# A change to a kernel

A Trainium2 kernel in raw Bass. Each change is traced through the code before it is run; then its result is given, and at the end why.

## The inputs

From the reference program:

~~~python
D_MODEL = 1024
BATCH = 1
SEQ = 512
DEPTH = 2
CHUNK = 64
Q_BLOCK = 128
ATT_HEADS = 8
ATT_HEAD_DIM = 64
ATT_WIDTH = ATT_HEADS * ATT_HEAD_DIM
IDX_HEADS = 8
IDX_HEAD_DIM = 64
TOPK_MAX = 256
POOL_GROUPS = 4
POOL_GROUP_DIM = 64
POOL_WIDTH = POOL_GROUPS * POOL_GROUP_DIM
POOL_WINDOWS = (2, 4, 8, 16)
CONV_WIDTH = 256
CONV_KERNEL = 31
MIX_WIDTH = ATT_WIDTH + POOL_WIDTH + CONV_WIDTH
IN_SIZES = (ATT_WIDTH, ATT_WIDTH, ATT_WIDTH,
            IDX_HEADS * IDX_HEAD_DIM, IDX_HEAD_DIM, IDX_HEADS,
            POOL_WIDTH,
            2 * CONV_WIDTH)
N_IN = sum(IN_SIZES)
N_GROUPS = 4
EXPERTS_PER_GROUP = 4
EXPERT_HIDDEN = 512
TOP_K_EXPERTS = 2
EPS = 1e-6
kernel_name = "hybrid_dsa_pool_conformer_hiermoe"
_drawn_inputs = setup_inputs
def setup_inputs(seed: int = 0) -> dict:
    key = jax.random.key(seed)
    ks = jax.random.split(key, 24)
    f32 = jnp.float32
    n = lambda k, shape: jax.random.normal(k, shape, f32)
    L, D, G, E, H = DEPTH, D_MODEL, N_GROUPS, EXPERTS_PER_GROUP, EXPERT_HIDDEN
    return {
        "x": n(ks[0], (BATCH, SEQ, D)),
        "norm1_g": 1.0 + 0.02 * n(ks[1], (L, D)),
        "w_in": n(ks[2], (L, D, N_IN)) * D ** -0.5,
        "pool_w": n(ks[3], (L, POOL_GROUPS, POOL_GROUP_DIM, POOL_GROUP_DIM)) * POOL_GROUP_DIM ** -0.5,
        "pool_scale": 1.0 + 0.02 * n(ks[4], (L, POOL_WIDTH)),
        "dw_w": n(ks[5], (L, CONV_KERNEL, CONV_WIDTH)) * CONV_KERNEL ** -0.5,
        "dw_b": 0.02 * n(ks[6], (L, CONV_WIDTH)),
        "conv_ln_g": 1.0 + 0.02 * n(ks[7], (L, CONV_WIDTH)),
        "conv_ln_b": 0.02 * n(ks[8], (L, CONV_WIDTH)),
        "pw_w": n(ks[9], (L, CONV_WIDTH, CONV_WIDTH)) * CONV_WIDTH ** -0.5,
        "pw_b": 0.02 * n(ks[10], (L, CONV_WIDTH)),
        "w_out": n(ks[11], (L, MIX_WIDTH, D)) * MIX_WIDTH ** -0.5,
        "norm2_g": 1.0 + 0.02 * n(ks[12], (L, D)),
        "rg_w": n(ks[13], (L, D, G)) * D ** -0.5,
        "rg_b": 0.01 * n(ks[14], (L, G)),
        "re_w": n(ks[15], (L, D, G * E)) * D ** -0.5,
        "re_b": 0.01 * n(ks[16], (L, G * E)),
        "w_gate": n(ks[17], (L, G, E, D, H)) * D ** -0.5,
        "w_up": n(ks[18], (L, G, E, D, H)) * D ** -0.5,
        "w_down": n(ks[19], (L, G, E, H, D)) * H ** -0.5,
        "final_g": 1.0 + 0.02 * n(ks[20], (D,)),
    }
def setup_inputs(seed=0):
    import zlib
    import numpy as np
    out = dict(_drawn_inputs(seed))
    spreads = {}
    factors = {'re_b': 2.879, 'final_g': 2.957}
    for name, (base, spread) in spreads.items():
        noise = np.random.default_rng([zlib.crc32(name.encode()), seed]).standard_normal(out[name].shape)
        drawn = base * np.exp(spread * noise) if base else spread * noise
        out[name] = __import__('jax').numpy.asarray(drawn.astype(out[name].dtype))
    for name, factor in factors.items():
        out[name] = (out[name] * factor).astype(out[name].dtype)
    return out
~~~

## The kernel

This version passes the check below. Parts that the changes do not touch are left out, as marked.

~~~python
from contextlib import ExitStack
import numpy as np
import concourse.bass as bass
from concourse import mybir
F32 = mybir.dt.float32
F32R = mybir.dt.float32r
I32 = mybir.dt.int32
ALU = mybir.AluOpType
ACT = mybir.ActivationFunctionType
AX = mybir.AxisListType.X
P = 128
D = 1024
SEQ = 512
DEPTH = 2
TT = SEQ // P
# ... lines 16 to 22 left out
NG, NE, TOPE = 4, 4, 2
E = NG * NE
HID = 512
EPS = 1e-6
ATT_SCALE = float(HD) ** -0.5
IDX_SCALE = float(HD) ** -0.5 * float(HEADS) ** -0.5
# ... lines 29 to 36 left out
PIECES_MIX = PIECES_IN + 8
PIECES_E = 12
PIECES_L = PIECES_MIX + E * PIECES_E
RAW = 12
SHARE = 4
RING_E = 2 * RAW
DEEP = 16
FIRST = RING_E + DEEP
HOT_AT = 5
RAW_EARLY = 8
FIRST_SLOTS = (*range(RAW_EARLY), *range(RAW, RAW + 6), *range(RAW_EARLY, RAW), *range(RING_E, FIRST), *range(RAW + 6, RING_E))
SPL = 4
G = 32
SG = 2
CAP = SG * G
QC = D // 4
EXTRA = TOPE * SEQ // (CAP + 1)
LAST = 2
STORED = E - LAST
ZERO_ROW = STORED * CAP
SUM_BANK = (2, 4, 6, 0)
Y_BANK = (6, 0)
D_BANK = 0
AHEAD = 4
HI_AHEAD = 1
SUM_FREE = ((2, 3, 4, 5, 6, 7), (0, 1))
TILES = E + EXTRA
OVER_ROW = ZERO_ROW + P
KEYS = [P * (b + 1) for b in range(TT)]
SC_AT = [None, 0, 256, 640]
SCORES = 1152
PAIRS = HEADS // 2
UNITS = TT * PAIRS
FILL = {1: 15, 2: 12, 3: 6, 4: 4, 5: 6}
HEAD_UNITS = TT * HEADS
TAPS_V = 2 * TAPS
TAPS_QI = (6, 3, 3, 0)
TAPS_KI = (6, 6, 6, 6)
TAPS_FRONT = 57
DOTS = [(2 * j + d, b) for j in range(HEADS // 2) for d, b in ((0, 1), (1, 2), (0, 3), (1, 1), (0, 2), (1, 3))]
DOTS_THREES = {3: 6, 5: 1, 7: 1, 9: 2, 11: 1, 13: 1, 15: 2, 17: 1, 19: 1, 21: 2}
DOTS_SPLIT = (3, 11, 19)
OUT_SPLIT = (2, 5, 8, 13)
OUT_ORDER = (4, 5, 6, 7, 0, 1, 2, 3)
TOPK_ROUND_OF = (13, 14, 15)
VECS = TAPS + 5
V_DWB, V_LNG, V_LNB, V_PWB, V_PSC = range(TAPS, TAPS + 5)
C_ID, C_TRI, C_ONE, C_IOTA = 0, 128, 256, 384
C_REV, C_TOK, C_PW, C_PH = 512, 516, 520, 522
# ... lines 86 to 92 stand in the diff
A_HROW = 0
A_QT, A_KT = 0, 2048
A_V = 4096
A_KI = 6144
A_P = A_KI
A_HPAD = 7168
A_ACC = A_HPAD + 2 * 542
A_SQ = A_ACC + 1024
A_U = A_SQ + 1024
A_UT = A_U + 2 * 528
A_SC = A_UT + 2 * 528
A_MB0 = A_SC + SCORES
A_L = A_MB0 + 128
A_PT = A_L + 1024
A_O = A_PT + 1024
A_N = A_O + 512
def trunk(nc, t, out):
    with ExitStack() as ctx:
        def sb(name, shape, dt=F32):
            return ctx.enter_context(nc.sbuf_tensor(name, shape, dt))
        def sem(name):
            return ctx.enter_context(nc.semaphore(name))
        arena = sb("arena", [P, A_N])
        x = sb("x_sb", [P, TT, D])
        with nc.sbuf_tensor("deep", [P, DEEP, 2, 512], F32) as deep:
            pass
        a_hi = sb("a_hi", [P, DC, SEQ], F32R)
        a_lo = sb("a_lo", [P, DC, SEQ], F32R)
        w_hi = sb("w_hi", [P, SPL, 1024], F32R)
        w_lo = sb("w_lo", [P, SPL, 1024], F32R)
        raw = sb("raw", [P, RAW, 1024])
        gain = sb("gain", [P, D])
        cst = sb("cst", [P, C_N])
        pw = sb("pw", [P, 2, CW])
        pbd = sb("pbd", [P, DEPTH, 2, P])
        rw_flat = sb("rw", [P, DEPTH * DC * 20 + RW_COLS - 20])
        rw = rw_flat[:, 0:DEPTH * DC * 20].rearrange("p (l c n) -> p l c n", l=DEPTH, c=DC)
        first_of = sb("first_of", [P, E])
        rb = sb("rb", [P, DEPTH, 20])
        chan = sb("chan", [P, DEPTH, 2, VECS])
        widx = sb("widx", [P, TT, HEADS])
        top8 = sb("top8", [P, 3, 8])
        stat = sb("stat", [P, 2, HEAD_UNITS])
        lnv = sb("lnv", [P, 3, TT])
        rinv = sb("rinv", [P, HEADS])
        nrm = sb("nrm", [P, 4, TT])
        tab = sb("tab", [P, SG, E], I32)
        tab_over = sb("tab_over", [P, EXTRA], I32)
        tabf = sb("tabf", [P, 2 * E])
        warm = sb("warm", [P, 2 + 2 * DEPTH])
        yidx = sb("yidx", [P, 2, TOPE, TT], I32)
        e2k = sb("e2k", [P, TOPE, TT])
        p2k = sb("p2k", [P, TOPE, TT])
        last = sb("last", [P, LAST, TOPE, TT])
# ... lines 147 to 152 stand in the diff
        gates = sb("gates", [P, TOPE, TT])
        ps = ctx.enter_context(nc.psum_tensor("ps", [P, 8, 512], F32))
# ... lines 155 to 160 stand in the diff
                return v.rearrange("p (a n) -> p a n", a=dims[0])
            return v
        hrow = ar(A_HROW, 4096, TT, D)
        qT, kT = ar(A_QT, 2048, 4, SEQ), ar(A_KT, 2048, 4, SEQ)
        qiT, v_sb = ar(A_V, 2048, 4, SEQ), ar(A_V, 2048, 4, SEQ)
        kiT, wT = ar(A_KI, 512), ar(A_KI + 512, 512)
        hpad = ar(A_HPAD, 1084, 2, 542)
        acc = ar(A_ACC, 1024, 2, SEQ)
        sq = ar(A_SQ, 1024, 2, SEQ)
        u = ar(A_U, 1056, 2, 528)
        ut = ar(A_UT, 1056, 2, 528)
        mask = [arena[:, A_MB0:A_MB0 + P]] + [arena[:, A_SC + SC_AT[b]:A_SC + SC_AT[b] + KEYS[b]] for b in range(1, TT)]
        lsb = ar(A_L, 1024, 2, 512)
        probs = [lsb, ar(A_P, 1024, 2, 512)]
        pTs = [ar(A_PT, 1024, 2, 512), gain[:].rearrange("p (a n) -> p a n", a=2)]
        osb = ar(A_O, 512)
        vrows = ar(A_PT, DEPTH * CW, DEPTH, CW)
        pl = hpad[:, :, 30:542]
        xg = gain[:, 0:CAP * 8]
        xT = [ar(A_V + e * CAP * 8, CAP * 8) for e in range(2)]
        actT = [ar(A_V + 2 * CAP * 8, CAP * 4), pw[:].rearrange("p a n -> p (a n)")[:, 0:CAP * 4]]
        slu = ar(A_O, CAP * 4, SG, P)
        ysb = ar(A_L, CAP * 8)
        xg_over, slu_over, act_over = ar(A_V, D), ar(A_V + 1024, HID), ar(A_V + 1536, HID)
# ... lines 185 to 187 left out
        y_hi = [[a_hi[0:CAP, 2 * x + h, :] for h in range(2)] for x in range(LAST)]
        y_lo = [[a_lo[0:CAP, 2 * x + h, :] for h in range(2)] for x in range(LAST)]
        squares = ar(A_SC, D)
        zeros = ar(A_SC, D)
# ... lines 192 to 195 left out
        ident = cst[:, C_ID:C_ID + P]
        ones = cst[:, C_ONE:C_ONE + P]
        tri = cst[:, C_TRI:C_TRI + P]
# ... lines 199 to 206 left out
        R = {}
        for name, dims in (("lg", (TT, 20)), ("gd", (TT, 4)), ("ge", (TT, 4)), ("ei", (TT, 4)), ("t4", (TT, 4)), ("og", (TT, 4)),
# ... lines 209 to 212 left out
                           ("c2", (TOPE, TT)), ("d2", (TOPE, TT)), ("ex", (E,)), ("cum", (E,)), ("base", (E,)), ("oe", (EXTRA,)), ("count", (E,)),
                           ("hot", (TT * TOPE, 2 * E))):
            n = int(np.prod(dims))
# ... lines 216 to 225 left out
        assert EXTRA * E <= 2 * TOPE * TT * E
        R["cmp"] = arena[:, tm_at:tm_at + EXTRA * E].rearrange("p (j e) -> p j e", j=EXTRA)
        assert at <= A_SC + SCORES, at
        head = sb("head", [P, 2, 16])[:]
# ... lines 230 to 244 left out
        y_zero = sem("y_zero")
# ... lines 246 to 253 left out
        rlog_ready, lgt_set, rtok_ready, exp_in, exp_out, route_set, pos_ready, hot_set, tab_ready, tab_set, ovx_set = (
            sem(n) for n in ("rlog_ready", "lgt_set", "rtok_ready", "exp_in", "exp_out", "route_set", "pos_ready", "hot_set",
                             "tab_ready", "tab_set", "ovx_set"))
        tabf_set = sem("tabf_set")
        h2_stored = sem("h2_stored")
        xg_in = [sem(f"xg_in{s}") for s in range(SG)]
        xt_set, silu_set, mul_set, at_set, y_set, y_stored = (
            sem(n) for n in ("xt_set", "silu_set", "mul_set", "at_set", "y_set", "y_stored"))
# ... lines 262 to 266 left out
        class Over:
            def __init__(self, tag):
# ... lines 269 to 278 left out
                self.y_stored = sem(f"y_stored{tag}")
# ... lines 280 to 283 left out
        slot_of, turn, before = [], [], []
        for n in range(DEPTH * PIECES_L):
            k = n % PIECES_L - PIECES_MIX
            if k < 0:
                slot = k % RAW
            elif k < FIRST:
                slot = FIRST_SLOTS[k]
            else:
                slot = (k - FIRST) % RING_E
            same = [k for k in range(n) if slot_of[k] == slot]
            slot_of.append(slot)
# ... lines 295 to 300 left out
        def at_slot(slot, w=1024):
            if slot >= RING_E:
                return deep[:, slot - RING_E]
            if slot >= RAW:
                return side[slot - RAW]
            return raw[:, slot, 0:w].rearrange("p (a n) -> p a n", a=2)
# ... lines 307 to 320 left out
        def load_over(sp, O, n, sources):
# ... lines 322 to 324 left out
            for b, src in enumerate(sources):
                sp.dma_start(dst[G * b:G * b + G], src.rearrange("a p (h n) -> (a p) h n", h=2)).then_inc(O.raw_in, 16)
# ... lines 327 to 373 left out
        def hidden(e, a):
            return ps[:, gu_bank(e):gu_bank(e) + SG, a * P:(a + 1) * P]
# ... lines 376 to 379 left out
        def _(sp):
            for tt in range(TT):
                sp.dma_start(x[:, tt, :], t["x"][0, tt * P:(tt + 1) * P, :]).then_inc(x_in[tt], 16)
            for l in range(DEPTH):
# ... lines 384 to 393 left out
                def load_expert_pieces(first, behind):
                    for k in range(first, behind):
# ... lines 396 to 415 left out
                sp.wait_ge(ovx_set, l + 1)
                load_expert_pieces(DEEP + RAW + SIDE_ROWS, E * PIECES_E)
                extra = sp.value_load(ovx[0:1, EXTRA:EXTRA + 1], min_val=0, max_val=EXTRA)
                with sp.If(extra > 0):
                    sp.wait_ge(w_used, (l + 1) * PIECES_L)
                    for j in range(EXTRA):
                        e = sp.value_load(ovx[0:1, j:j + 1], min_val=0, max_val=E - 1)
                        for c in range(8):
                            load_over(sp, over[l], j * PIECES_E + c,
                                      [t["w_gu"][bass.ds(e + l * E, 1), 4 * (c % 2) + b, G * (c // 2):G * (c // 2) + G, :] for b in range(4)])
                        for d in range(4):
                            load_over(sp, over[l], j * PIECES_E + 8 + d,
                                      [t["w_dn"][bass.ds(e + l * E, 1), b, G * d:G * d + G, :] for b in range(4)])
                    sp.wait_ge(over[l].w_lo_set, EXTRA * PIECES_E)
# ... lines 430 to 434 left out
        def _(pool):
# ... lines 436 to 441 left out
            pool.dma_start(cst[:], t["shape_constants"]).then_inc(cst_in, 16)
            pool.dma_start(vrows[0:TAPS], t["dw_w"].rearrange("l k c -> k l c")).then_inc(chan_in, 16)
            for row, name in ((V_DWB, "dw_b"), (V_LNG, "conv_ln_g"), (V_LNB, "conv_ln_b"), (V_PWB, "pw_b"), (V_PSC, "pool_scale")):
                pool.dma_start(vrows[row:row + 1], t[name].unsqueeze(0)).then_inc(chan_in, 16)
            for v in (hpad[:, :, 0:30], u[:, :, 0:16], ut[:, :, 0:16], pbd[:]):
                g.memset(v, 0.0).then_inc(pads, 1)
            g.memset(mask[0], 0.0).then_inc(pads, 1)
            pool.wait_ge(pads, 6)
            g.memset(arena[0:CHUNK, A_MB0 + CHUNK:A_MB0 + P], MASKED).then_inc(pads, 1)
            pool.wait_ge(ht_lo, DC)
            pool.dma_start(rb[:, :, 0:NG], t["rg_b"].partition_broadcast(P)).then_inc(tiny_in, 16)
            pool.dma_start(rb[:, :, NG:20], t["re_b"].partition_broadcast(P)).then_inc(tiny_in, 16)
            for l in range(DEPTH):
                pool.dma_start(rw[:, l, :, 0:NG], t["rg_w"][l].rearrange("(c p) n -> p c n", p=P),
                               allow_slow_non_contiguous=True).then_inc(tiny_in, 16)
                pool.dma_start(rw[:, l, :, NG:20], t["re_w"][l].rearrange("(c p) n -> p c n", p=P),
                               allow_slow_non_contiguous=True).then_inc(tiny_in, 16)
                for h in range(2):
                    pool.dma_start(pbd[h * 64:(h + 1) * 64, l, :, h * 64:(h + 1) * 64],
                                   t["pool_w"][l, h::2].rearrange("g c d -> c g d")).then_inc(tiny_in, 16)
            for l in range(DEPTH):
                if l:
                    pool.wait_ge(pw_ready, 2 * l)
                    pool.wait_ge(w_used, l * PIECES_L)
                pool.dma_start(pw[:], t["pw_w"][l].rearrange("(c p) n -> p c n", p=P)).then_inc(pw_in, 16)
# ... lines 467 to 474 stand in the diff
                for tt in range(TT):
                    pool.wait_ge(hrow_set, 4 * k + tt + 1)
                    pool.dma_start(h2d[l][tt * P:(tt + 1) * P, :], hrow[:, tt, :]).then_inc(h2_stored, 16)
                pool.wait_ge(tab_set, 2 * l + 1)
                pool.wait_ge(h2_stored, 16 * TT * (l + 1))
                def gather(e, groups):
                    for s in groups:
                        if l or e:
                            pool.wait_ge(xt_set, SG * (E * l + e - 1) + s + 1)
                        pool.indirect_dma_start(xg[:, s * QC:(s + 1) * QC], None, h2q[l],
                                                bass.IndirectOffsetOnAxis(ap=tab[:, s, e:e + 1], axis=0),
# ... lines 486 to 496 stand in the diff
                store(STORED - 2)
                pool.wait_ge(xt_set, SG * E * (l + 1))
# ... lines 499 to 507 stand in the diff
                        if q == LATE_FREE:
                            pool.wait_ge(w_used, (l + 1) * PIECES_L - 8)
                        pool.indirect_dma_start(late_rows[q], None, yd,
                                                bass.IndirectOffsetOnAxis(ap=yidx[:, 0, k, tt:tt + 1], axis=0)).then_inc(yc_in[tt], 16)
                pool.wait_ge(ovx_set, l + 1)
                extra = pool.value_load(ovx[0:1, EXTRA:EXTRA + 1], min_val=0, max_val=EXTRA)
                with pool.If(extra > 0):
                    pool.wait_ge(late_add, TT * TOPE * (l + 1))
                    pool.wait_ge(over[l].tab_step, TABLES)
                    for j in range(EXTRA):
                        if j:
                            pool.wait_ge(over[l].xt_ready, 2 * j)
                        pool.indirect_dma_start(xg_over, None, h2d[l], bass.IndirectOffsetOnAxis(ap=tab_over[:, j:j + 1], axis=0)
                                                ).then_inc(over[l].xg_in, 16)
                        pool.wait_ge(over[l].y_set, 2 * (j + 1))
                        for h in range(2):
                            pool.dma_start(yd[OVER_ROW + j * P:OVER_ROW + (j + 1) * P, h * 512:(h + 1) * 512], y_over[h]).then_inc(over[l].y_stored, 16)
                    pool.wait_ge(over[l].y_stored, 32 * EXTRA)
                    for k in range(TOPE):
                        if k:
                            pool.wait_ge(over[l].xg_in, 16 * (EXTRA + TT))
                        for tt in range(TT):
                            pool.indirect_dma_start(x[:, tt, :], None, yd, bass.IndirectOffsetOnAxis(ap=yidx[:, 1, k, tt:tt + 1], axis=0),
                                                    compute_op=ALU.add).then_inc(over[l].xg_in, 16)
        @block.tensor
        def _(pe):
# ... lines 534 to 594 left out
            def project(l, g, banks, first=0):
                for q in range(first, DC * len(project_cols(g))):
# ... lines 597 to 628 left out
            def router(l):
                pe.wait_ge(lgt_set, 4 * (l + 1))
                for tt in range(TT):
                    mm = T.matmul(ps[:, 4, tt * 32:tt * 32 + 20], lgT[:, tt * P:(tt + 1) * P], cst[:, C_SEL:C_SEL + 20], start=True, stop=True)
# ... lines 633 to 646 left out
                for s in range(SG):
                    for c in range(4):
                        mm = T.matmul(ps[G * c:G * c + G, 5, s * G:(s + 1) * G], ident[:, s * G:(s + 1) * G], tabf[:], start=True, stop=True)
# ... lines 650 to 652 left out
            def over_tables(l):
                pe.wait_ge(over[l].tab_step, HOTS)
                for q in range(TT * TOPE):
                    mm = T.matmul(ps[:, 3, 0:2 * EXTRA], slot_hot[:, q, :], R["hot"][:, q, 0:2 * EXTRA], start=(q == 0), stop=(q == TT * TOPE - 1))
                mm.then_inc(over[l].tab_step, 1)
            def expert_gu(l, e):
                g = E * l + e
                n = gu_piece(l, e)
                def product(b, s):
                    piece = at_slot(slot_of[n + b])
                    rows = xT[e % 2][:, (b * SG + s) * G:(b * SG + s + 1) * G]
                    for c in range(4):
                        o = ps[G * c:G * c + G, gu_bank(e) + s, 0:QC].rearrange("p (a n) -> p a n", a=2)
                        mm = T.matmul(o, rows, piece[:, :, c * P:(c + 1) * P], start=b == 0, stop=b == 7)
                    return mm
                if e == 0:
                    for s in range(SG):
                        pe.wait_ge(xt_set, SG * g + s + 1)
                        for b in range(8):
# ... lines 672 to 674 left out
                            if s == SG - 1:
                                mm.then_inc(w_used, 1)
                    return
                pe.wait_ge(xt_set, SG * (g + 1))
                if e >= 2:
                    pe.wait_ge(mul_set, g)
                for b in range(8):
                    pe.wait_ge(*landed(n + b))
                    for s in range(SG):
                        mm = product(b, s)
                    mm.then_inc(w_used, 1)
            def expert_down(l, e):
# ... lines 687 to 689 left out
                if e == STORED:
                    pe.wait_ge(put_set, LAST * (l + 1))
                elif e:
                    pe.wait_ge(y_set, STORED * l + min(e, STORED))
                for b in range(4):
                    pe.wait_ge(*landed(n + b))
                    piece = at_slot(slot_of[n + b])
                    if e < STORED:
                        for s in range(SG):
                            act = actT[e % 2][:, (b * SG + s) * G:(b * SG + s + 1) * G]
                            for c in range(4):
                                mm = T.matmul(ps[G * c:G * c + G, D_BANK + s, 0:QC], act,
                                              piece[:, c // 2, c % 2 * QC:(c % 2 + 1) * QC],
                                              start=b == 0, stop=b == 3)
                    else:
                        for h in range(2):
                            mm = T.matmul(ps[0:CAP, Y_BANK[e - STORED] + h, :], actT[e % 2][:, b * CAP:(b + 1) * CAP], piece[:, h, :],
# ... lines 707 to 714 left out
            def last_sums(l, x, tt, done=None):
                start, stop = x == 0, x == LAST - 1
                for h in range(2):
# ... lines 718 to 720 left out
                    put = put_last[x][0:CAP, tt * P:(tt + 1) * P]
# ... lines 722 to 762 left out
            def channel_columns():
                pe.wait_ge(chan_in, 16 * 6)
                for l in range(DEPTH):
                    for h in range(2):
                        mm = T.transpose(ps[:, 4, (2 * l + h) * VECS:(2 * l + h + 1) * VECS],
                                         vrows[0:VECS, l, h * P:(h + 1) * P], cst[0:VECS, C_ID:C_ID + VECS])
                mm.then_inc(chan_t, 1)
            pe.wait_ge(dve_step, 1)
            spin(0, 28, zeros[:, 0:P], zeros[:, 0:P])
            pe.wait_ge(cst_in, 16)
            for l in range(DEPTH):
# ... lines 774 to 781 left out
                for tt in range(TT):
                    mm = T.transpose(ps[:, 3, tt * HEADS:(tt + 1) * HEADS], wT[64:72, tt * P:(tt + 1) * P],
                                     cst[64:72, C_ID + 64:C_ID + 72])
# ... lines 785 to 927 left out
                pe.wait_ge(ovx_set, l + 1)
                extra = pe.value_load(ovx[0:1, EXTRA:EXTRA + 1], min_val=0, max_val=EXTRA)
# ... lines 930 to 942 left out
                with pe.If(extra > 0):
                    over_tables(l)
                    pe.wait_ge(over[l].tab_step, TABLES)
                    for j in range(EXTRA):
# ... lines 947 to 950 left out
                    pe.wait_ge(over[l].y_set, 2 * EXTRA)
        @block.scalar
        def _(sc):
# ... lines 954 to 979 left out
                    root(2)
                    square(3)
                else:
                    for tt in range(3):
                        square(tt)
                        root(tt)
                    for q in range(4):
                        norm_copy(k, 0, q)
                    square(3)
                root(3)
            def norm_copy(k, half, q):
                sc.wait_ge(ht_ready, DC * k + 4 * half + q + 1)
                A.copy(hT[q][:, :, half * HALF:(half + 1) * HALF], ps[:, 4 * half + q, :].rearrange("p (a n) -> p a n", a=2)).then_inc(ht_hi, 1)
            def norm_hi(k, chunks):
                for c in chunks:
                    sc.wait_ge(ht_ready, DC * k + c + 1)
                    g = DC * (k // 2) + c
                    A.activation(a_hi[:, c, :], ps[:, c, :], ACT.Copy, scale=gcol[:, g:g + 1]).then_inc(ht_hi, 1)
            def silu(l, e):
                g = E * l + e
                sc.wait_ge(w_used, gu_piece(l, e) + 8)
                if g:
                    sc.wait_ge(at_set, g)
                A.activation(slu, hidden(e, 0), ACT.Silu).then_inc(silu_set, 1)
# ... lines 1004 to 1010 stand in the diff
                    sc.wait_ge(put_ready, LAST * l + x + 1)
                    A.activation(put_last[x], ps[:, 6 + x, :], ACT.Copy).then_inc(put_set, 1)
            def last_y(l, x):
                sc.wait_ge(w_used, down_piece(l, STORED + x) + 4)
                for h in range(2):
                    A.activation(y_hi[x][h], ps[0:CAP, Y_BANK[x] + h, :], ACT.Copy).then_inc(ylast_hi, 1)
            def over_xt(O, j):
                for h in range(2):
                    sc.wait_ge(O.xt_ready, 2 * j + h + 1)
                    A.activation(a_hi[:, 4 * h:4 * h + 4, 0:P], ps[:, 2 + h, :].rearrange("p (q n) -> p q n", q=4),
                                 ACT.Copy).then_inc(O.xt_hi, 1)
            def over_silu(O, j):
                sc.wait_ge(O.w_used, PIECES_E * j + 8)
                A.activation(slu_over, ps[:, 0, :], ACT.Silu).then_inc(O.silu_set, 1)
            def over_at(O, j):
                sc.wait_ge(O.at_ready, j + 1)
                A.activation(a_hi[:, 0:4, P:2 * P], ps[:, 4, :].rearrange("p (q n) -> p q n", q=4), ACT.Copy).then_inc(O.at_hi, 1)
            def over_y(O, j):
                sc.wait_ge(O.w_used, PIECES_E * j + 12)
                if j:
                    sc.wait_ge(O.y_stored, 32 * j)
                A.activation(y_over[0], ps[:, 5, :], ACT.Copy, scale=gslot_over[:, j:j + 1]).then_inc(O.y_set, 1)
            for l in range(DEPTH):
                n0 = l * PIECES_L
# ... lines 1035 to 1165 left out
                sc.wait_ge(ovx_set, l + 1)
                extra = sc.value_load(ovx[0:1, EXTRA:EXTRA + 1], min_val=0, max_val=EXTRA)
# ... lines 1168 to 1171 left out
                with sc.If(extra > 0):
# ... lines 1173 to 1175 left out
                    for j in range(EXTRA):
# ... lines 1177 to 1184 left out
                    sc.wait_ge(O.w_used, EXTRA * PIECES_E)
# ... lines 1186 to 1191 left out
        def _(ve):
            V = nc.vector
            steps = [0]
            def link(ins):
                steps[0] += 1
                ins.then_inc(dve_step, 1)
                ve.wait_ge(dve_step, steps[0])
# ... lines 1199 to 1268 left out
            def last_choice():
                for x in range(LAST):
                    ins = V.tensor_scalar(last[:, x], e2k[:], float(STORED + x), None, ALU.is_equal)
# ... lines 1272 to 1277 left out
            def last_hot(x):
                for tt in range(TT):
                    ins = V.tensor_scalar(hot_last[x][:, tt, :], cst[:, C_IOTA:C_IOTA + P], lslot[:, x, tt:tt + 1], None, ALU.is_equal)
# ... lines 1281 to 1309 left out
            def pooling(l, part):
                table = cst[:, C_PH:C_PH + 32].rearrange("p (m n) -> p m n", m=2)
# ... lines 1312 to 1323 left out
                if part in (4, 5):
                    m = part - 4
                    for r, s in ((slice(0, 64), ut[0:64, m, 16:528]), (slice(64, 128), pl[64:128, m, :])):
                        ins = V.scalar_tensor_tensor(out=ut[r, m, 16:528], in0=s, scalar=cst[r, C_PW + m:C_PW + m + 1],
# ... lines 1328 to 1331 left out
            def route(l):
                def b4(a):
                    return a.unsqueeze(2).to_broadcast([P, TT, 4])
                rev = cst[:, C_REV:C_REV + 4].unsqueeze(1).to_broadcast([P, TT, 4])
# ... lines 1336 to 1343 left out
                def first_of_largest(d, hot):
                    link(V.scalar_tensor_tensor(out=R["t4"], in0=d, scalar=0.0, in1=rev, op0=ALU.is_ge, op1=ALU.mult))
# ... lines 1346 to 1368 left out
                link(V.tensor_tensor(R["tm"], cst[:, C_IOTA:C_IOTA + E].unsqueeze(1).unsqueeze(1).to_broadcast(by_expert),
                                     R["m12"], ALU.mult))
                link(V.tensor_reduce(R["e2"], R["tm"], AX, ALU.add))
                ve.wait_ge(exp_out, 2 * l + 2)
                link(V.tensor_reduce(R["gs"], R["ge"], AX, ALU.add))
                link(V.scalar_tensor_tensor(out=R["den"], in0=R["fe"], scalar=1.0, in1=R["gs"], op0=ALU.add, op1=ALU.mult))
                link(V.reciprocal(gates[:, 0, :], R["den"]))
                link(V.tensor_tensor(gates[:, 1, :], gates[:, 0, :], R["fe"], ALU.mult))
                hot = R["hot"].rearrange("p (k t) n -> p k t n", k=TOPE)
                V.tensor_tensor(hot[:, :, :, 0:E], R["m12"],
                                cst[:, C_BACK:C_BACK + TT].unsqueeze(1).unsqueeze(3).to_broadcast(by_expert), ALU.mult)
                link(V.tensor_tensor(hot[:, :, :, E:2 * E], R["m12"], gates[:].unsqueeze(3).to_broadcast(by_expert), ALU.mult))
                ve.wait_ge(pos_ready, l + 1)
                here = ps[:, 2, 0:TT * E].rearrange("p (t e) -> p t e", t=TT).unsqueeze(1).to_broadcast(by_expert)
                link(V.tensor_tensor(R["tm"], here, R["m12"], ALU.mult))
                link(V.tensor_reduce(R["p2"], R["tm"], AX, ALU.add))
                slots()
                ve.wait_ge(tab_ready, 2 * l + 1)
                V.tensor_copy(tabf[:], ps[:, 3, 0:2 * E]).then_inc(tabf_set, 1)
                V.tensor_copy(R["count"], ps[:, 2, TT * E:(TT + 1) * E])
                ve.wait_ge(tab_ready, 2 * l + 2)
                here = ps[:, 5, 0:SG * 2 * E].rearrange("p (s n) -> p s n", s=SG)
                V.tensor_scalar(tab[:], here[:, :, 0:E], 4.0, cst[:, C_QUAD:C_QUAD + 1], ALU.mult, ALU.add).then_inc(tab_set, 1)
                V.tensor_copy(gslot[:], here[:, :, E:2 * E]).then_inc(tab_set, 1)
            def slots(done=hot_set):
                for k in range(TOPE):
                    for tt in range(TT):
                        V.tensor_scalar(slot_hot[:, TT * k + tt, :], cst[:, C_IOTA:C_IOTA + P], R["p2"][:, k, tt:tt + 1], None,
# ... lines 1397 to 1402 stand in the diff
                V.scalar_tensor_tensor(out=R["b2"], in0=e2k[:], scalar=float(CAP), in1=p2k[:], op0=ALU.mult, op1=ALU.add)
                V.tensor_scalar(R["c2"], e2k[:], float(STORED), None, ALU.is_lt)
                link(V.tensor_tensor_scan(R["cum"], cst[:, C_ONE:C_ONE + E], R["ex"], 0.0, ALU.mult, ALU.add))
                link(V.scalar_tensor_tensor(out=R["c2"], in0=p2k[:], scalar=float(CAP), in1=R["c2"], op0=ALU.is_lt, op1=ALU.mult))
                V.tensor_tensor(first_of[:], R["cum"], R["ex"], ALU.subtract)
                V.tensor_copy(ovx[:, EXTRA:EXTRA + 1], R["cum"][:, E - 1:E])
                link(V.scalar_tensor_tensor(out=R["c2"], in0=R["b2"], scalar=float(-ZERO_ROW), in1=R["c2"], op0=ALU.add, op1=ALU.mult))
                V.tensor_scalar(yidx[:, 0], R["c2"], float(ZERO_ROW), None, ALU.add)
                link(V.tensor_tensor(R["cmp"], R["cum"].unsqueeze(1).to_broadcast([P, EXTRA, E]),
                                     cst[:, C_IOTA:C_IOTA + EXTRA].unsqueeze(2).to_broadcast([P, EXTRA, E]), ALU.is_le))
                link(V.tensor_reduce(R["oe"], R["cmp"], AX, ALU.add))
                V.tensor_scalar(ovx[:, 0:EXTRA], R["oe"], float(E - 1), None, ALU.min).then_inc(ovx_set, 1)
            def over_rows(l):
                by_expert = [P, TOPE, TT, E]
                O = over[l]
                chain = [TT]
                def step(ins):
                    chain[0] += 1
                    ins.then_inc(O.tab_step, 1)
                    ve.wait_ge(O.tab_step, chain[0])
                V.tensor_scalar(R["v2"], p2k[:], float(CAP), None, ALU.is_ge)
                V.tensor_scalar(R["d2"], e2k[:], float(1 - E), None, ALU.add)
                step(V.tensor_tensor(R["m12"], cst[:, C_IOTA:C_IOTA + E].unsqueeze(1).unsqueeze(1).to_broadcast(by_expert),
                                     e2k[:].unsqueeze(3).to_broadcast(by_expert), ALU.is_equal))
                V.tensor_copy(R["c2"], R["v2"])
                step(V.tensor_tensor(R["tb"], first_of[:].unsqueeze(1).unsqueeze(1).to_broadcast(by_expert), R["m12"], ALU.mult))
                step(V.tensor_reduce(R["b2"], R["tb"], AX, ALU.add))
                for q in range(CAP + P, SEQ, P):
                    step(V.scalar_tensor_tensor(out=R["c2"], in0=p2k[:], scalar=float(q), in1=R["c2"], op0=ALU.is_ge, op1=ALU.add))
                step(V.scalar_tensor_tensor(out=p2k[:], in0=R["c2"], scalar=float(-P), in1=p2k[:], op0=ALU.mult, op1=ALU.add))
                V.scalar_tensor_tensor(out=p2k[:], in0=R["v2"], scalar=float(P - CAP), in1=p2k[:], op0=ALU.mult, op1=ALU.add)
# ... lines 1434 to 1437 left out
                V.tensor_scalar(R["d2"], e2k[:], float(E), None, ALU.is_ge)
                step(V.scalar_tensor_tensor(out=R["b2"], in0=e2k[:], scalar=float(P), in1=p2k[:], op0=ALU.mult, op1=ALU.add))
                step(V.scalar_tensor_tensor(out=R["d2"], in0=R["b2"], scalar=float(OVER_ROW - ZERO_ROW - E * P), in1=R["d2"], op0=ALU.add, op1=ALU.mult))
                V.tensor_scalar(yidx[:, 1], R["d2"], float(ZERO_ROW), None, ALU.add)
                for k in range(TOPE):
                    for tt in range(TT):
                        q = TT * k + tt
                        V.tensor_scalar(slot_hot[:, q, :], cst[:, C_IOTA:C_IOTA + P], p2k[:, k, tt:tt + 1], None, ALU.is_equal)
                        for part, value in enumerate((cst[:, C_TOK + tt:C_TOK + tt + 1], gates[:, k, tt:tt + 1])):
                            ins = V.scalar_tensor_tensor(out=R["hot"][:, q, part * EXTRA:(part + 1) * EXTRA],
                                                         in0=cst[:, C_IOTA + E:C_IOTA + TILES], scalar=e2k[:, k, tt:tt + 1],
                                                         in1=value.to_broadcast([P, EXTRA]), op0=ALU.is_equal, op1=ALU.mult)
                ins.then_inc(O.tab_step, 1)
                ve.wait_ge(O.tab_step, PRODUCTS)
                V.tensor_copy(tab_over[:], ps[:, 3, 0:EXTRA])
                V.tensor_copy(gslot_over[:], ps[:, 3, EXTRA:2 * EXTRA]).then_inc(O.tab_step, 1)
            def rows_t(l, e):
# ... lines 1455 to 1457 left out
                there = xT[e % 2].rearrange("p (b s i) -> p s b i", b=8, s=SG)
                for s in range(SG):
                    ve.wait_ge(xg_in[s], 16 * (g + 1))
                    V.transpose(there[:, s], xg[:, s * QC:(s + 1) * QC].rearrange("p (b i) -> p b i", b=8)).then_inc(xt_set, 1)
            def hidden_t(l, e):
                g = E * l + e
                ve.wait_ge(silu_set, g + 1)
                for s in range(SG):
# ... lines 1466 to 1471 left out
                V.transpose(actT[e % 2].rearrange("p (b s i) -> p s b i", b=4, s=SG),
                            slu.rearrange("p s (b i) -> p s b i", b=4)).then_inc(at_set, 1)
            def last_y(l, x):
                for h in range(2):
                    ve.wait_ge(ylast_hi, 2 * LAST * l + 2 * x + h + 1)
                    V.tensor_tensor(y_lo[x][h], ps[0:CAP, Y_BANK[x] + h, :], y_hi[x][h].bitcast(F32), ALU.subtract).then_inc(ylast_lo, 1)
# ... lines 1478 to 1489 left out
            def over_y(O, j):
                ve.wait_ge(O.w_used, PIECES_E * j + 12)
                if j:
                    ve.wait_ge(O.y_stored, 32 * j)
                V.tensor_scalar(y_over[1], ps[:, 6, :], gslot_over[:, j:j + 1], None, ALU.mult).then_inc(O.y_set, 1)
            link(V.memset(zeros, 0.0))
            for l in range(DEPTH):
# ... lines 1497 to 1513 left out
                def glu(m):
                    ve.wait_ge(sig_set, 2 * l + m + 1)
                    V.tensor_tensor(hpad[:, m, 30:542], ps[:, CONV_BANK[m], :], lsb[:, m, :], ALU.mult).then_inc(glu_set, 1)
                    ve.wait_ge(glu_set, 2 * l + m + 1)
                tap = 0
                glu(0)
                for j, ahead in enumerate(TAPS_QI):
                    for k in range(ahead):
                        conv(l, tap)
                        tap += 1
                    if j == PIECES_GROUP - 1:
                        glu(1)
                    lo(ve, n0 + 4 + j)
                if l == 0:
                    ve.wait_ge(tiny_in, 16 * (2 + 4 * DEPTH))
                    V.memset(rw_flat[:, DEPTH * DC * 20:], 0.0).then_inc(rw_split, 1)
                for j, ahead in enumerate(TAPS_KI):
                    for k in range(ahead):
                        conv(l, tap)
                        tap += 1
                    lo(ve, n0 + 8 + j, 2 * GROUPS[G_KI][1])
                while tap < TAPS_FRONT:
                    if tap == TAPS_FRONT - 8:
                        lo(ve, n0 + 12)
                    conv(l, tap)
                    tap += 1
                ve.wait_ge(widx_set, l + 1)
                if l == 0:
                    ve.wait_ge(y_zero, 16 * (1 + EXTRA))
                for v, (h, b) in enumerate(DOTS):
                    ve.wait_ge(relu_set, 24 * l + v + 1)
                    src, w = lsb[:, v % 2, 0:KEYS[b]], widx[:, b, h:h + 1]
                    if v < 3:
                        V.tensor_scalar(mask[b], src, w, None, ALU.mult).then_inc(idx_acc, 1)
                    else:
                        ve.wait_ge(idx_acc, 27 * l + v - 2)
                        V.scalar_tensor_tensor(out=mask[b], in0=src, scalar=w, in1=mask[b],
                                               op0=ALU.mult, op1=ALU.add).then_inc(idx_acc, 1)
                    if v in DOTS_SPLIT:
                        lo(ve, n0 + 13 + DOTS_SPLIT.index(v))
                ve.wait_ge(idx_acc, 27 * l + 24)
                for b in range(1, TT):
                    V.memset(mask[b][0:CHUNK, KEYS[b] - CHUNK:KEYS[b]], NEG_INADM).then_inc(idx_acc, 1)
                ve.wait_ge(idx_acc, 27 * (l + 1))
                def o_lo(b):
                    ve.wait_ge(o_hi_set, TT * l + b + 1)
                    V.tensor_tensor(a_lo[:, 0:4, b * P:(b + 1) * P], osb.rearrange("p (q n) -> p q n", q=4),
                                    a_hi[:, 0:4, b * P:(b + 1) * P].bitcast(F32), ALU.subtract).then_inc(o_lo_set, 1)
                def o_inverse(b):
                    ve.wait_ge(exp_set, HEAD_UNITS * l + HEADS * (b + 1))
                    if b:
                        ve.wait_ge(r_ready, TT * l + b)
                    V.reciprocal(rinv[:], stat[:, 1, HEADS * b:HEADS * (b + 1)]).then_inc(rinv_set, 1)
                def o_scale(b):
                    ve.wait_ge(r_ready, TT * l + b + 1)
                    ve.wait_ge(pv_ready, UNITS * l + PAIRS * (b + 1))
                    link(V.tensor_copy(osb, ps[:, 2, :]))
# ... lines 1571 to 1656 left out
                ve.wait_ge(ovx_set, l + 1)
                extra = ve.value_load(ovx[0:1, EXTRA:EXTRA + 1], min_val=0, max_val=EXTRA)
                with ve.If(extra > 0):
# ... lines 1660 to 1669 left out
                    for j in range(EXTRA):
# ... lines 1671 to 1674 left out
                        over_at(O, j)
                        for k in range(8, 12):
                            over_lo(ve, O, PIECES_E * j + k)
                        over_y(O, j)
                    ve.wait_ge(O.y_set, 2 * EXTRA)
                    V.memset(ps[:].rearrange("p a n -> p (a n)"), 0.0).then_inc(O.y_set, 1)
                    ve.wait_ge(O.y_set, 2 * EXTRA + 1)
                    ve.wait_ge(O.xg_in, 16 * (EXTRA + TT * TOPE))
                with ve.Else():
                    last_y(l, 0)
                    add_late(l, 0)
                    add_late(l, 1)
                    last_y(l, 1)
                    add_late(l, 2)
                    add_late(l, 3)
            norm_rows(2 * DEPTH, lambda tt: add_sum(DEPTH - 1, tt))
_INS = ["x", "norm1_g", "w_in", "pool_w", "pool_scale", "dw_w", "dw_b", "conv_ln_g", "conv_ln_b", "pw_w", "pw_b",
        "w_out", "norm2_g", "rg_w", "rg_b", "re_w", "re_b", "w_gate", "w_up", "w_down", "final_g"]
def shape_constants():
    c = np.zeros((P, C_N), np.float32)
    c[:, C_ID:C_ID + P] = np.eye(P)
    c[:, C_TRI:C_TRI + P] = np.triu(np.ones((P, P)), 1)
    c[:, C_ONE:C_ONE + P] = 1.0
    c[:, C_IOTA:C_IOTA + P] = np.arange(P)
# ... lines 1699 to 1704 stand in the diff
        rows = slice(64 * r, 64 * r + 64)
        c[rows, C_PW + m] = 1.0 / w
        c[rows, C_PH + 16 * m:C_PH + 16 * m + 16] = 1.0 / np.minimum(np.arange(1, 17), w)
    return c
def laid_out(inputs):
    a = {name: np.asarray(inputs[name]) for name in _INS}
    w_in, w_gate, w_up, w_down = (a.pop(name) for name in ("w_in", "w_gate", "w_up", "w_down"))
    a["shape_constants"] = shape_constants()
    for g, (c0, w) in enumerate(GROUPS):
        cols = w_in[:, :, c0:c0 + w].reshape(DEPTH, PIECES_GROUP, 2, P, w)
        a[f"w_in{g}"] = cols.transpose(0, 1, 3, 2, 4).reshape(DEPTH, PIECES_GROUP, P, 2 * w)
    both = np.concatenate([w_gate, w_up], axis=-1).reshape(DEPTH * E, 4, 8, G, 2 * HID)
    a["w_gu"] = both.transpose(0, 2, 1, 3, 4).reshape(DEPTH * E, 8, P, 2 * HID)
    a["w_dn"] = w_down.reshape(DEPTH * E, 4, 4, G, D).transpose(0, 2, 1, 3, 4).reshape(DEPTH * E, 4, P, D)
    return {name: np.ascontiguousarray(v) for name, v in a.items()}
def kernel(**inputs):
    import concourse.bacc as _bacc
    from concourse.bass_utils import run_bass_kernel_spmd as _run
    nc = _bacc.Bacc("TRN2", target_bir_lowering=False, num_devices=1)
    arrays, t = {}, {}
    for name, a in laid_out(inputs).items():
        arrays[f"in_{name}"] = a
        t[name] = nc.dram_tensor(f"in_{name}", a.shape, mybir.dt.from_np(a.dtype), kind="ExternalInput").ap()
    cols = np.ascontiguousarray(np.asarray(inputs["norm1_g"]).reshape(DEPTH, DC, P).transpose(2, 0, 1).reshape(P, DEPTH * DC))
# ... lines 1729 to 1734 left out
~~~

## The check

Each version is built for the chip and then run in the instruction-level simulator with its race detector on. The run must end, and the outputs must be finite and agree with the reference within bounds. A version can fail by a data race, a semaphore race, a deadlock, NaN or inf, wrong values, a read of memory that it has not written, or a refusal by the build. The simulator fills memory that was never written with NaN and refuses most reads of bytes that still belong to an earlier tile. The race detector takes semaphore waits and drains, with what follows from them, as order. Queue order serves between TensorE's matmuls and transposes, except in the row-tile case below; on another engine it does not order a compute instruction's write after an earlier compute instruction's read, whatever the distance. It also counts as data races, when nothing orders them, two engines on one PSUM bank and 32-partition quadrant, reads included; two matmuls from different row tiles of one tiling mode into one bank and quadrant; and two Pool instructions in which different Q7 cores both read or both write the same 16 partitions, the cores being counted from each operand's start partition. A wait on an engine's compute instruction covers its earlier compute instructions. Most reads of SBUF or PSUM bytes last written under another tensor's name are refused, padding included.

## Change 1, to the kernel above

~~~diff
--- before.py
+++ after.py
@@ -86,7 +86,8 @@
 C_SEL = C_PH + 32
 C_QUAD = C_SEL + 20
 C_BACK = C_QUAD + 1
-C_N = C_BACK + TT
+C_DST = C_BACK + TT
+C_N = C_DST + SG * E
 RW_COLS = 64
 HOTS, PRODUCTS, TABLES = 18, 19, 20
 HALF = SEQ // 2
@@ -147,6 +148,7 @@
         lpos = sb("lpos", [P, LAST, TOPE, TT])
         lslot = sb("lslot", [P, LAST, TT])
         gslot = sb("gslot", [P, SG, E])
+        ydst = sb("ydst", [P, SG, E], I32)
         gslot_over = sb("gslot_over", [P, EXTRA])
         gcol = sb("gcol", [P, DEPTH * DC])
         ovx = sb("ovx", [P, EXTRA + 1], I32)
@@ -155,6 +157,7 @@
         h2d = [nc.dram_tensor(f"h2_rows{l}", (SEQ, D), F32, kind="Internal").ap() for l in range(DEPTH)]
         h2q = [rows.rearrange("t (q n) -> (t q) n", q=4) for rows in h2d]
         yd = nc.dram_tensor("y_rows", (OVER_ROW + EXTRA * P, D), F32, kind="Internal").ap()
+        ydq = yd.rearrange("r (c n) -> (r c) n", c=4)
         def ar(at, n, *dims):
             v = arena[:, at:at + n]
             if len(dims) == 2:
@@ -467,8 +470,9 @@
                 if l == 0:
                     pool.wait_ge(sig_set, 2)
                     pool.wait_ge(dve_step, 1)
-                    for tile in range(1 + EXTRA):
-                        pool.dma_start(yd[ZERO_ROW + tile * P:ZERO_ROW + (tile + 1) * P, :], zeros).then_inc(y_zero, 16)
+                    for first in range(0, OVER_ROW + EXTRA * P, P):
+                        rows = min(P, OVER_ROW + EXTRA * P - first)
+                        pool.dma_start(yd[first:first + rows, :], zeros[0:rows]).then_inc(y_zero, 16)
                 k = 2 * l + 1
                 pool.wait_ge(pv_ready, UNITS * (l + 1))
                 gain_load(k)
@@ -486,11 +490,14 @@
                                                 bounds_check=4 * SEQ - 1, oob_is_err=False).then_inc(xg_in[s], 16)
                 def store(e):
                     pool.wait_ge(y_set, STORED * l + e + 1)
-                    rows = yd[e * CAP:(e + 1) * CAP, :].rearrange("(s i) (c n) -> c i s n", s=SG, c=4)
-                    for c in range(4):
-                        pool.dma_start(rows[c], ysb[G * c:G * c + G, :].rearrange("i (s n) -> i s n", s=SG)).then_inc(y_stored, 16)
+                    for s in range(SG):
+                        pool.indirect_dma_start(ydq, bass.IndirectOffsetOnAxis(ap=ydst[:, s, e:e + 1], axis=0), ysb[:, s * QC:(s + 1) * QC], None,
+                                                bounds_check=4 * ZERO_ROW - 1, oob_is_err=False).then_inc(y_stored, 16)
                 for e in range(E):
                     gather(e, range(SG - 1))
+                    if e == 4:
+                        pool.wait_ge(ovx_set, l + 1)
+                        pool.wait_ge(y_zero, 16 * -(-(OVER_ROW + EXTRA * P) // P))
                     if e >= 4:
                         store(e - 4)
                     gather(e, (SG - 1,))
@@ -499,9 +506,7 @@
                 if l == DEPTH - 1:
                     gain_load(k + 1)
                 store(STORED - 1)
-                if l == 0:
-                    pool.wait_ge(y_zero, 16 * (1 + EXTRA))
-                pool.wait_ge(y_stored, 64 * STORED * (l + 1))
+                pool.wait_ge(y_stored, 16 * SG * STORED * (l + 1))
                 for tt in range(TT):
                     for k in range(TOPE):
                         q = TOPE * tt + k
@@ -1004,7 +1009,7 @@
             def y_rows(l, e):
                 sc.wait_ge(w_used, down_piece(l, e) + 4)
                 if l or e:
-                    sc.wait_ge(y_stored, 64 * (STORED * l + e))
+                    sc.wait_ge(y_stored, 16 * SG * (STORED * l + e))
                 A.copy(ysb.rearrange("p (s n) -> p s n", s=SG), ps[:, D_BANK:D_BANK + SG, 0:QC]).then_inc(y_set, 1)
             def put_copies(l):
                 for x in range(LAST):
@@ -1397,6 +1402,10 @@
                                         ALU.is_equal).then_inc(done, 1)
             def extras(l):
                 ve.wait_ge(tab_set, 2 * (l + 1))
+                empty = R["cmp"].rearrange("p j e -> p (j e)")[:, 0:SG * E].rearrange("p (s e) -> p s e", s=SG)
+                here = ps[:, 5, 0:SG * 2 * E].rearrange("p (s n) -> p s n", s=SG)[:, :, 0:E]
+                link(V.tensor_scalar(empty, here, 0.0, float(4 * ZERO_ROW), ALU.is_ge, ALU.mult))
+                V.tensor_tensor(ydst[:], empty, cst[:, C_DST:C_N].rearrange("p (s e) -> p s e", s=SG), ALU.add)
                 link(V.tensor_scalar(R["ex"], R["count"], float(CAP), None, ALU.is_gt))
                 for q in range(CAP + P, SEQ, P):
                     link(V.scalar_tensor_tensor(out=R["ex"], in0=R["count"], scalar=float(q), in1=R["ex"], op0=ALU.is_gt, op1=ALU.add))
@@ -1699,6 +1708,8 @@
     c[:, C_SEL:C_SEL + 20] = np.arange(P)[:, None] % RW_COLS == np.arange(20)
     c[:, C_REV:C_REV + 4] = [4, 3, 2, 1]
     c[:, C_QUAD] = 4 * SEQ + np.arange(P) // G
+    slot = np.arange(SG)[:, None] * G + np.arange(E) * CAP
+    c[:, C_DST:C_N] = (4 * (slot.reshape(1, -1) + (np.arange(P) % G)[:, None]) + (np.arange(P) // G)[:, None])
     c[:, C_BACK:C_BACK + TT] = np.arange(SEQ).reshape(TT, P).T - SEQ
     c[:, C_TOK:C_TOK + TT] = np.arange(SEQ).reshape(TT, P).T
     for m, r, w in ((0, 0, 2), (0, 1, 4), (1, 0, 8), (1, 1, 16)):
~~~

### Trace

1. Hunks in order.
   - `C_DST` adds SG*E = 32 constant columns and moves `C_N`.
   - `ydst` is a new [P, 2, 16] I32 SBUF tensor of 128 bytes per partition.
   - `ydq` is a quarter-row view of `yd`.
   - The zeroing loop of `yd` now covers the whole tensor, reads `zeros` and increments `y_zero`.
   - `store` becomes SG = 2 indirect scatters through `ydst`, with `y_stored` at 32 per expert.
   - At e == 4 Pool gets waits on `ovx_set` and `y_zero`. The old Pool wait on `y_zero` is removed, and the `y_stored` totals change on Pool and ScalarE.
   - `extras` gains two Vector instructions that read PSUM bank 5 and write `R["cmp"]` and `ydst`.
   - `shape_constants` fills the new columns.

2. Constants. EXTRA = 1024 // 65 = 15. STORED = 14 and CAP = 64, so ZERO_ROW = 896, OVER_ROW = 1024, and `yd` has 1024 + 15*128 = 2944 rows. `C_PH` = 522, so C_SEL = 554, C_QUAD = 574, C_BACK = 575, C_DST = 579 and C_N = 611. The growth is 128 bytes for `cst` and 128 for `ydst`. That is small, and the full SBUF total cannot be formed.

3. Are the index values right? On partition p = G*c + i, `slot` is s*32 + e*64, and the constant is 4*(s*32 + e*64 + i) + c.
   - First, e = 0, s = 0, p = 0: 0.
   - Middle, e = 5, s = 1, p = 70 (c = 2, i = 6): 4*(32 + 320 + 6) + 2 = 1434, row 358, quarter 2.
   - Last stored, e = 13, s = 1, p = 127: 4*(32 + 832 + 31) + 3 = 3583 = 4*896 - 1, exactly the bound.
   
   `ysb[:, s*QC:(s+1)*QC]` holds quarter c of slot s*32 + i on that partition, because expert_down puts column quarter c on `ps[G * c:G * c + G, D_BANK + s, 0:QC]`. The old rearranged store gave the same placement.

4. Does an empty slot get skipped? `C_BACK` values are token - 512, so a filled slot has `here` < 0 and an empty one has 0. `is_ge` 0 then times 3584 gives an index of at least 3584, above `bounds_check=4 * ZERO_ROW - 1`. Empty rows keep zeros, or layer 0 data in layer 1. Below ZERO_ROW the combine reads only rows that a token chose with p2 < CAP, so no such row reaches a result. All values are below 2^24, exact in fp32. Indices in one scatter are unique among the in-bounds ones, as the Trainium skill's DMA page asks.

5. `y_stored` counts. Each store adds 2*16 = 32. ScalarE at e waits for 32*(14*l + e): 0 at the start, 32 at e = 1, 416 at e = 13, 448 at l = 1. Pool waits for 448*(l+1). All stores issued so far are covered each time, so these counts agree.

6. Who writes `ydst` before Pool reads it? `V.tensor_tensor(ydst[:], ...)` is followed on Vector by the instructions ending in `.then_inc(ovx_set, 1)`, and a wait covers earlier Vector instructions. Pool waits for `ovx_set` l+1 at e == 4, before store(0). That closes the read. `empty` is written under `link`, so its read is ordered. The two SBUF inputs of the add start at partition 0, and one input of `empty` is PSUM, which Vector may read.

7. The bank 5 read in `extras` is new. The previous readers of bank 5 were followed by `tab_set`. If the call to `extras` comes after `rows_t` has released expert 0 or 1, TensorE may be writing bank 5. Both `gu_bank` and the call place are left out, so this stays open as a possible hazard, and it belongs to a late point of layer 0.

8. Now the zeroing loop. `range(0, 2944, 128)` gives 23 trips: first = 0, 128, ..., 2816. 2944 is 23*128, so each has rows = 128. `y_zero` ends at 23*16 = 368. The new Pool wait is 16*ceil(2944/128) = 368, which agrees, and it orders the zeroing before the scatters, whose earliest is store(0).

9. Who else waits on `y_zero`? Vector in layer 0, before the DOTS loop: `ve.wait_ge(y_zero, 16 * (1 + EXTRA))`, which is 16*16 = 256. The diff does not touch it. Before the change 16 DMAs were issued in all and 256 meant all of them had landed. After it, 256 is a partial count of 368.

10. What does that wait protect? `zeros = ar(A_SC, D)` covers arena columns A_SC to A_SC + 1023. `mask[1]` is A_SC + 0 to 255, `mask[2]` 256 to 639, and `mask[3]` 640 to 1151. Directly after the wait, v = 0 does `V.tensor_scalar(mask[b], src, w, ...)` with b = 1, over the first 256 columns of `zeros`. Each of the 23 DMAs reads all 1024 columns. At least seven DMAs are not covered by the wait, so their reads and the mask writes are unordered.

11. Could something else order them? Between v = 0 and the DMAs stand `relu_set`, `widx_set` and `sig_set`. These come from other engines, and the printed Pool code after the zero loop first waits for `pv_ready`, which is later attention work. No printed wait on full completion of the DMAs lies before the DOTS loop. Pool reaches its 368 wait only in the expert loop. Nothing closes it.

12. What kind of fault is met first? The Trainium skill's DMA page says that two in-flight DMAs sharing one semaphore let a wait pass on the later one's engine completions, and that nothing orders DMAs across the 16 engines. With 23 DMAs in flight on `y_zero`, issued by Pool with no wait between them, the threshold 256 can be reached by increments of DMAs 17 to 23 in place of some of the first 16. So different increments can meet the wait, and increments after it are unordered with it. The passing code avoids this shape where printed: `x_in[tt]`, `xg_in[s]` and `yc_in[tt]` are separate, while `tiny_in` (10 DMAs, 160) and `chan_in` (6 DMAs, 96) are awaited in full.

13. Weighing. Index arithmetic, bounds, `y_stored` and the `ydst` hand-over close. The Vector wait of 256 against 368 does not close, on any schedule. It is itself an ambiguous wait, and the mask write after it races with DMA reads of `zeros`. The wait comes before the write, so a semaphore race is the forecast first failure, with a data race on the same bytes close behind. The open bank 5 question comes later.

Verdict before the run: it fails with a semaphore race (chance of passing: 4 in 100).

### Result

The version failed with a semaphore race.

~~~text
SemaphoreRace: DVE (I-22175) waits for semaphore $160 y_zero >= 256, which can be met by Pool (I-8848) (incremented it to 16), Pool (I-8849) (incremented it to 32), Pool (I-8850) (incremented it to 48), Pool (I-8851) (incremented it to 64), Pool (I-8852) (incremented it to 80), Pool (I-8853) (incremented it to 96), Pool (I-8854) (incremented it to 112), Pool (I-8855) (incremented it to 128), Pool (I-8856) (incremented it to 144), Pool (I-8857) (incremented it to 160), Pool (I-8858) (incremented it to 176), Pool (I-8859) (incremented it to 192), Pool (I-8860) (incremented it to 208), Pool (I-8861) (incremented it to 224), Pool (I-8862) (incremented it to 240), Pool (I-8863) (incremented it to 256) and also by Pool (I-8855) (incremented it to 128), Pool (I-8856) (incremented it to 144), Pool (I-8857) (incremented it to 160), Pool (I-8858) (incremented it to 176), Pool (I-8859) (incremented
~~~

## Trying a fix

Steps 9 and 12 found it: the message's DVE wait for `y_zero >= 256` is the untouched `ve.wait_ge(y_zero, 16 * (1 + EXTRA))`, while Pool now issues 23 increments of 16. The cut message shows two sets meeting it. Vector must wait for all 368.

~~~diff
--- before.py
+++ after.py
@@ -1549,5 +1549,5 @@
                 ve.wait_ge(widx_set, l + 1)
                 if l == 0:
-                    ve.wait_ge(y_zero, 16 * (1 + EXTRA))
+                    ve.wait_ge(y_zero, 16 * -(-(OVER_ROW + EXTRA * P) // P))
                 for v, (h, b) in enumerate(DOTS):
                     ve.wait_ge(relu_set, 24 * l + v + 1)
~~~

At 368 only the complete set of 23 DMAs meets the Vector wait, so every read of `zeros` precedes the mask writes. Pool issues them all without waiting for Vector, so the higher count adds no cycle, and no space is used. What weighs against a pass is hidden until now: the new bank 5 read in `extras`, whose call is left out, and the Pool wait on `ovx_set` at `e == 4`. Chance of passing: 66 in 100.

The patched version passed the check.

With 368 the check finds neither the semaphore race nor the data race of steps 10 and 13; the patched version was not run on a chip. The scatters and the larger zeroing loop stay as the change made them. No other printed wait on `y_zero` needs mending.

"Pool issues them all without waiting for Vector" is false: `pool.wait_ge(dve_step, 1)` precedes them. Vector gives that increment long before the patched wait, so no cycle arises.

## Why change 1 failed

The deciding rule is in the message and agrees with the Trainium skill's DMA page: in-flight DMAs sharing a semaphore can fill each other's counts, and only the full increment means that the data landed. In the passing kernel there were 16 such DMAs, so the threshold was the full total and could be met one way only.

By those rules a chip is exposed too. `mask[1]` starts at `A_SC`, where `zeros` lies, so a lagging DMA could copy scores into `yd`, the row at `ZERO_ROW` included. Whether the timing allows it is not run.

The trace in hindsight. The forecast of the trace was right. Steps 8, 9 and 12 decided it, and they hold. Recounted: EXTRA 15, 2944 rows, C_N 611, the indices 1434 and 3583, and the `y_stored` totals 32, 416 and 448 all hold.

Step 7 rested on left-out lines, `gu_bank` and the call place of `extras`. The patched version keeps that bank 5 read and passed, so the check finds no conflict there; the printed lines alone do not show what orders it.

To carry over. When a change alters how many DMAs increment a semaphore, recount the total and compare it with every wait on that semaphore on every engine, above all waits outside the diff that protect reuse of the DMA's source buffer.
